# A change to a kernel

A Trainium2 kernel in raw Bass. Each change is traced through the code before it is run; then its result is given, and at the end why.

## The inputs

From the reference program:

~~~python
D_MODEL = 1024
BATCH = 1
SEQ = 512
DEPTH = 1
DEC_BATCH = 8
DEC_SEQ = 16
PAST_LEN = 1024
CHUNK = 64
GLA_BLOCK = 16
EPS = 1e-6
SSD_HEADS = 16
SSD_HEAD_DIM = 64
SSD_INNER = SSD_HEADS * SSD_HEAD_DIM
SSD_GROUPS = 2
SSD_STATE = 128
SSD_CONV = 4
SSD_CONV_DIM = SSD_INNER + 2 * SSD_GROUPS * SSD_STATE
GLA_HEADS = 4
GLA_DK = 128
GLA_DV = 256
GLA_RANK = 16
GLA_TAU = 16.0
ML_HEADS = 4
ML_DK = 256
ML_DV = 256
ML_INNER = ML_HEADS * ML_DV
FFN_HIDDEN = -(-8 * D_MODEL // (3 * 256)) * 256
IN_SPLITS = (SSD_INNER, SSD_CONV_DIM, SSD_HEADS,
             GLA_HEADS * GLA_DK, GLA_HEADS * GLA_DK, GLA_HEADS * GLA_DV,
             GLA_HEADS * GLA_DV, GLA_RANK,
             ML_HEADS * ML_DK, ML_HEADS * ML_DK, ML_INNER,
             ML_HEADS, ML_HEADS, ML_INNER,
             3 * D_MODEL)
IN_DIM = sum(IN_SPLITS)
kernel_name = 'gated_parallel_ssd_gla_mlstm_stream_step'
~~~

The reference program's inputs, by name, type and shape:

~~~text
x_prompt: float32 [1, 512, 1024]
x_sample: float32 [8, 16, 1024]
c_prompt: float32 [1, 1024]
c_sample: float32 [8, 1024]
state_ssd_conv: float32 [1, 8, 3, 1536]
state_ssd: float32 [1, 8, 16, 64, 128]
state_gla: float32 [1, 8, 4, 128, 256]
state_mlstm_c: float32 [1, 8, 4, 256, 256]
state_mlstm_n: float32 [1, 8, 4, 256]
state_mlstm_m: float32 [1, 8, 4]
w_ada: float32 [1, 1024, 6144]
b_ada: float32 [1, 6144]
g_pre_mix: float32 [1, 1024]
g_post_mix: float32 [1, 1024]
g_pre_ffn: float32 [1, 1024]
g_post_ffn: float32 [1, 1024]
w_in: float32 [1, 1024, 12840]
ssd_conv_w: float32 [1, 4, 1536]
ssd_conv_b: float32 [1, 1536]
ssd_dt_bias: float32 [1, 16]
ssd_a_log: float32 [1, 16]
ssd_d: float32 [1, 16]
ssd_norm: float32 [1, 1024]
gla_w_gate: float32 [1, 16, 512]
gla_b_gate: float32 [1, 512]
gla_norm: float32 [1, 1024]
ml_b_i: float32 [1, 4]
ml_b_f: float32 [1, 4]
ml_b_o: float32 [1, 1024]
ml_norm: float32 [1, 1024]
b_branch: float32 [1, 3072]
w_br_ssd: float32 [1, 1024, 1024]
w_br_gla: float32 [1, 1024, 1024]
w_br_ml: float32 [1, 1024, 1024]
w_out: float32 [1, 1024, 1024]
w_ffn_gate: float32 [1, 1024, 2816]
w_ffn_up: float32 [1, 1024, 2816]
w_ffn_down: float32 [1, 2816, 1024]
~~~

## The kernel

This version passes the check below. Parts that the changes do not touch are left out, as marked.

~~~python
from contextlib import ExitStack
import numpy as np
import concourse.bass as bass
from concourse import mybir
F32 = mybir.dt.float32
F32R = mybir.dt.float32r
BF16 = mybir.dt.bfloat16
ALU = mybir.AluOpType
ACT = mybir.ActivationFunctionType
AX = mybir.AxisListType.X
P = 128
D = 1024
KT = D // P
SEQ, DEC_B, DEC_S = 512, 8, 16
T = SEQ + DEC_B * DEC_S
NT = T // P
# ... lines 17 to 20 left out
XBC = 1536
# ... lines 22 to 104 left out
ADA_FIRST = 2 * D // CB
ADA_ALL = 6 * D // CB
QUADS = 4
# ... lines 108 to 110 left out
        last = nc.tensor.matmul(acc[j * 32:(j + 1) * 32, :], c_t[:, k, :], w[:, j * CB:(j + 1) * CB],
                                start=(k == 0), stop=(k == KT - 1))
# ... lines 113 to 151 left out
class Projection:
# ... lines 153 to 158 left out
        E = m.sem
# ... lines 160 to 195 left out
        self.blocks, self.free_at, held, at = {}, {}, [None] * 8, None
# ... lines 197 to 254 left out
        before = [k for k in range(n) if self.slot[k] == s]
# ... lines 256 to 277 left out
    def split_lo(self, dve, n, q):
# ... lines 279 to 283 left out
        self.nc.vector.tensor_tensor(lo[:, k, 0:w], raw[:, k, 0:w], hi[:, k, 0:w].bitcast(F32), ALU.subtract
# ... lines 285 to 287 left out
    def block_source(self, n, q):
        if self.chunks[n].how == "down":
            return self.raw[:, self.slot[n]].rearrange("p (k c) w -> p k (c w)", k=2)[:, q, :]
        if q == 2:
            return self.ffn.s1[:].rearrange("p (k c) -> p k c", k=4)
# ... lines 293 to 297 left out
    def block_hi(self, act, n, q):
# ... lines 299 to 301 left out
        if self.chunks[n].how == "wino":
            self.ffn.summed(act, n, q)
        self.nc.scalar.activation(self.block(self.hi, n, q), self.block_source(n, q), ACT.Copy).then_inc(self.hi_done, 1)
    def block_lo(self, dve, n, q):
        if self.chunks[n].how == "wino":
            self.ffn.sum(dve, n, q)
        dve.wait_ge(self.hi_done, self.index[n, q] + 1)
        self.nc.vector.tensor_tensor(self.block(self.lo, n, q), self.block_source(n, q),
                                     self.block(self.hi, n, q).bitcast(F32), ALU.subtract).then_inc(self.lo_done, 1)
# ... lines 311 to 315 left out
    def multiply(self, pe, u):
# ... lines 317 to 326 left out
        if c.how == "down":
            return self.ffn.multiply(pe, self.nth[u], n, x, self.out(u), self.acc_full)
        if c.how == "wino":
            return self.ffn.multiply_quarter(pe, n, x, self.out(u)[:, 0:HALF], self.acc_full)
# ... lines 331 to 362 left out
    def act_unit(self, act, u):
# ... lines 364 to 370 left out
        if u >= 2:
            self.act_store(act, u - 2)
            if self.units[u - 2][1] == 6 and self.how(u - 2) == "wino":
                self.ffn.split_hi(act, 2 * self.chunks[self.units[u - 2][0]].dst + 1, self.units[u - 2][0], 2)
# ... lines 375 to 403 left out
        elif c.how == "wino":
            self.ffn.act_quarter(act, u, n, x, acc[:, 0:HALF], read)
        elif c.how == "up" and x % 2 == 0:
            act.wait_ge(self.acc_full, u + 1)
            self.ffn.gate(act, self.nth[u] // 2, acc[:, 0:HALF], read)
    def act_late(self, act, u):
# ... lines 410 to 416 left out
        elif how == "up" and self.units[u][1] % 2 == 1:
            self.ffn.split_hi(act, self.nth[u] // 2, *self.units[u])
        elif how == "wino" and self.units[u][1] == 6:
            n = self.units[u][0]
            self.ffn.split_hi(act, 2 * self.chunks[n].dst, n, 0)
# ... lines 422 to 436 left out
    def dve_unit(self, dve, u):
# ... lines 438 to 458 left out
        elif c.how == "up" and x % 2 == 1:
            dve.wait_ge(self.acc_full, u + 1)
            self.ffn.up(dve, self.nth[u] // 2, acc[:, 0:HALF], read)
        elif c.how == "wino":
            self.dve_late(dve, u - 1)
            self.dve_last(dve, u - 2)
            self.ffn.dve_quarter(dve, u, n, x, acc[:, 0:HALF], read)
        elif c.how == "down":
            self.dve_late(dve, u - 1)
            self.dve_last(dve, u - 2)
            self.ffn.add(dve, u, self.nth[u], x, acc, read)
        if u and c.how not in ("wino", "down"):
            self.dve_late(dve, u - 1)
    def dve_late(self, dve, u):
# ... lines 473 to 475 left out
        elif how == "up" and self.units[u][1] % 2 == 1:
            self.ffn.split_lo(dve, self.nth[u] // 2, *self.units[u])
    def dve_last(self, dve, u):
        n, x = self.units[u]
        if self.how(u) == "wino" and x == 6:
            for half in range(2):
                self.ffn.split_lo(dve, 2 * self.chunks[n].dst + half, n, 2 * half)
# ... lines 483 to 516 left out
class Head(Stage):
# ... lines 518 to 528 left out
        self.bias, self.rows = m.sb("bias", [P, CB]), m.sb("rows", [P, CB])
# ... lines 530 to 536 left out
        E = self.m.sem
# ... lines 538 to 555 left out
    def act_start(self, act):
        E, nc = self.m.sem, self.nc
        act.wait_ge(E("c_in"), 32)
        nc.scalar.activation(self.c_silu[:], self.c_rows[:], ACT.Silu).then_inc(E("silu"), 1)
        for t in range(NT + 1):
# ... lines 561 to 564 left out
            if t:
                for q in range(2):
                    act.wait_ge(E("tr"), 2 * (t - 1) + q + 1)
                    nc.scalar.activation(self.xt[:, 4 * q:4 * q + 4, (t - 1) * P:t * P],
                                         self.mx[:, 2 * ((t - 1) % 2) + q, :].rearrange("p (k c) -> p k c", k=4), ACT.Copy
                                         ).then_inc(E("turned"), 1)
# ... lines 571 to 573 left out
        for part, k in self.ORDER:
# ... lines 575 to 586 left out
        E, nc, stat = self.m.sem, self.nc, self.stat
# ... lines 588 to 595 left out
    def dve_start(self, dve):
        E, nc = self.m.sem, self.nc
# ... lines 598 to 608 left out
        nc.vector.tensor_tensor(self.rows[:], self.proj.acc[:, 1], self.bias[:], ALU.add).then_inc(E("rows"), 1)
# ... lines 610 to 621 left out
        for n, (part, k) in enumerate(self.ORDER):
# ... lines 623 to 634 left out
            nc.vector.tensor_tensor(self.lo[at], self.xt[at], self.hi[at].bitcast(F32), ALU.subtract).then_inc(E("lo"), 1)
# ... lines 636 to 643 left out
    def pe_start(self, pe):
        E, nc = self.m.sem, self.nc
# ... lines 646 to 651 left out
        for t in range(NT):
            pe.wait_ge(E("xs"), t + 1)
            for q in range(2):
                if t >= 2:
                    pe.wait_ge(E("turned"), 2 * (t - 2) + q + 1)
# ... lines 657 to 667 left out
        pe.wait_ge(E("turned"), 2 * NT)
# ... lines 669 to 680 left out
class Convolution(Stage):
# ... lines 682 to 684 left out
    STEPS = [("conv", c) for c in range(XBC // P + 2)]
# ... lines 686 to 690 left out
        self.rows, self.bias_rows = early_rows[0:NR, 0:XBC], early_rows[0:8 * KT, XBC:XBC + P]
# ... lines 692 to 699 left out
        E = m.sem
# ... lines 701 to 784 left out
        at = self.bank(c) * 512
# ... lines 786 to 795 left out
        at = self.bank(c) * 512
# ... lines 797 to 818 left out
class Ssd(Stage):
# ... lines 820 to 822 left out
    STEPS = ([("prep", k) for k in (0, 4, 1, 2, 3)]
# ... lines 824 to 852 left out
        rows = lambda ap: ap.rearrange("(c a) (g j h) q n -> a g c (h q) j n", a=2, g=G, h=2)
# ... lines 854 to 863 left out
        E = self.m.sem
# ... lines 865 to 874 left out
        E = self.m.sem
# ... lines 876 to 878 left out
        E, kind = self.m.sem, step[0]
# ... lines 880 to 913 left out
        E, nc = self.m.sem, self.nc
# ... lines 915 to 925 left out
        E, i, g = self.m.sem, gi // 2, gi % 2
# ... lines 927 to 931 left out
        E, nc, sm, kind = self.m.sem, self.nc, self.sm, step[0]
# ... lines 933 to 980 left out
        E, i = self.m.sem, qi // 4
# ... lines 982 to 984 left out
        for part, da in enumerate((self.da_hi[:].bitcast(F32), self.da_lo[:])):
# ... lines 986 to 988 left out
        E = self.m.sem
# ... lines 990 to 995 left out
        part = self.w[:, g, 4 * half:4 * half + 4, :]
# ... lines 997 to 999 left out
        E, i, g = self.m.sem, gi // 2, gi % 2
# ... lines 1001 to 1005 left out
        E, i, g = self.m.sem, gi // 2, gi % 2
# ... lines 1007 to 1014 left out
        E, i, g = self.m.sem, gi // 2, gi % 2
# ... lines 1016 to 1020 left out
        E, i, g = self.m.sem, gi // 2, gi % 2
# ... lines 1022 to 1027 left out
        E = self.m.sem
# ... lines 1029 to 1033 left out
    def dve(self, dve, step):
        E, nc, sm, kind = self.m.sem, self.nc, self.sm, step[0]
# ... lines 1036 to 1043 left out
        elif step == ("prep", 4):
# ... lines 1045 to 1054 left out
            nc.vector.tensor_tensor(self.da_lo[:], sm[:, self.DA], self.da_hi[:].bitcast(F32), ALU.subtract)
# ... lines 1056 to 1066 left out
        elif step == ("prep", 2):
            dve.wait_ge(E("last"), 1)
            nc.vector.tensor_tensor(sm[:, self.TA], self.sums(1), sm[:, self.AC], ALU.subtract).then_inc(E("tail"), 1)
# ... lines 1070 to 1126 left out
        E, nc = self.m.sem, self.nc
# ... lines 1128 to 1137 left out
        E, nc, sq = self.m.sem, self.nc, self.sq[:, i % 2]
# ... lines 1139 to 1143 left out
        E, kind = self.m.sem, step[0]
# ... lines 1145 to 1155 left out
        E, nc = self.m.sem, self.nc
# ... lines 1157 to 1164 left out
        for part in range(2):
# ... lines 1166 to 1168 left out
        E, i, g = self.m.sem, gi // 2, gi % 2
# ... lines 1170 to 1181 left out
        E, nc, sm, kind = self.m.sem, self.nc, self.sm, step[0]
# ... lines 1183 to 1276 left out
class Gla(Stage):
# ... lines 1278 to 1281 left out
    STEPS = ([("gate", k) for k in range(3)] + [("ln", 0)]
# ... lines 1283 to 1305 left out
        rows = lambda ap: ap.rearrange("(c a) h k v -> a h k c v", a=2)
# ... lines 1307 to 1323 left out
        E = self.m.sem
# ... lines 1325 to 1329 left out
        E, s, tok = self.m.sem, i % 2, slice(i * P, (i + 1) * P)
# ... lines 1331 to 1335 left out
        E, s, tok = self.m.sem, i % 2, slice(i * P, (i + 1) * P)
# ... lines 1337 to 1345 left out
        E = self.m.sem
# ... lines 1347 to 1349 left out
        E, kind = self.m.sem, step[0]
# ... lines 1351 to 1386 left out
        E = self.m.sem
# ... lines 1388 to 1394 left out
        E, nc, kind = self.m.sem, self.nc, step[0]
# ... lines 1396 to 1433 left out
        E, nc, sq = self.m.sem, self.nc, self.sq
# ... lines 1435 to 1438 left out
    def pool(self, pool, step):
        E, nc, kind, W = self.m.sem, self.nc, step[0], self.W
        if kind == "tile":
            for i, t in self.active(step):
                n = self.NL[i]
                if t <= n + 1:
# ... lines 1445 to 1450 left out
                    if t < n:
# ... lines 1452 to 1454 left out
                        nc.gpsimd.tensor_tensor(e[:, :, 0, :], r, b[:, :, 0, :], ALU.subtract)
                        nc.gpsimd.tensor_tensor(e[:, :, 1, :], b[:, :, 1, :], r, ALU.subtract)
                    elif t == n:
                        nc.gpsimd.tensor_copy(e, bc)
                    else:
# ... lines 1460 to 1462 left out
                        nc.gpsimd.tensor_tensor(self.flat(e).rearrange("p (n w) -> p n w", w=w), end, b, ALU.subtract)
# ... lines 1464 to 1469 left out
        E, nc, n = self.m.sem, self.nc, self.NL[i]
# ... lines 1471 to 1490 left out
        E, nc, n = self.m.sem, self.nc, self.NL[i]
# ... lines 1492 to 1502 left out
        E = self.m.sem
# ... lines 1504 to 1513 left out
    def dve(self, dve, step):
        E, nc, kind, H = self.m.sem, self.nc, step[0], self.H
# ... lines 1516 to 1524 left out
        elif kind == "ln":
            for t in range(NT):
                dve.wait_ge(E("ln"), t + 1)
                nc.vector.scalar_tensor_tensor(self.la[:, t], self.la[:, t], 0.0, self.tmp_la[:, t], ALU.min,
                                               ALU.subtract).then_inc(E("la"), 1)
# ... lines 1530 to 1575 left out
        E, nc, kind, H, V = self.m.sem, self.nc, step[0], self.H, self.V
# ... lines 1577 to 1604 left out
        E, nc, n, H = self.m.sem, self.nc, self.NL[i], self.H
# ... lines 1606 to 1661 left out
class Mlstm(Stage):
# ... lines 1663 to 1668 left out
    STEPS = ([("gate", 0), ("gate", 1)]
# ... lines 1670 to 1700 left out
        rows = lambda ap: ap.rearrange("(c e) h (a p) k -> e h c p a k", e=2, p=P)
        self.c_rows, self.c_new_rows = rows(c_in), rows(out_sample[0])
    def over(self, eng):
        E = self.m.sem
# ... lines 1705 to 1710 left out
        E, s, tok = self.m.sem, i % 2, slice(i * P, (i + 1) * P)
# ... lines 1712 to 1715 left out
        E = self.m.sem
# ... lines 1717 to 1729 left out
        E = self.m.sem
# ... lines 1731 to 1733 left out
        E, kind, H = self.m.sem, step[0], self.H
# ... lines 1735 to 1784 left out
        E = self.m.sem
# ... lines 1786 to 1793 left out
        E, nc, kind, H = self.m.sem, self.nc, step[0], self.H
# ... lines 1795 to 1857 left out
        E, nc, sq = self.m.sem, self.nc, self.sq
# ... lines 1859 to 1871 left out
        E, nc, sm = self.m.sem, self.nc, self.sm[:, i % 2]
# ... lines 1873 to 1887 left out
        E = self.m.sem
# ... lines 1889 to 1897 left out
    def dve(self, dve, step):
        E, nc, kind, H = self.m.sem, self.nc, step[0], self.H
        if step == ("gate", 0):
# ... lines 1901 to 1910 left out
            nc.vector.scalar_tensor_tensor(self.gt[:, :, H:2 * H], self.gt[:, :, H:2 * H], 0.0, self.gt2[:, 2], ALU.min,
                                           ALU.subtract).then_inc(E("lf"), 1)
        elif step == ("gate", 1):
# ... lines 1914 to 1916 left out
            nc.vector.tensor_tensor(self.u[:], self.gt[:, :, 0:H], sums, ALU.subtract)
            dve.drain().then_inc(E("u"), 1)
        elif kind == "src":
# ... lines 1920 to 1928 left out
            nc.vector.tensor_tensor(sm[:, self.WI, :], sm[:, self.MI, :], sm[:, self.G, :], ALU.subtract)
            nc.vector.tensor_scalar(sm[:, self.F, :], sm[:, self.G, :], -1.0, None, ALU.mult)
            dve.drain().then_inc(E("neg_g"), 1)
        elif kind == "wts":
# ... lines 1933 to 1937 left out
            nc.vector.tensor_tensor(ends[:, 2, :], ends[:, 0, :], ends[:, 1, :], ALU.subtract)
# ... lines 1939 to 2020 left out
        E, nc, kind, H, mx = self.m.sem, self.nc, step[0], self.H, self.mx
# ... lines 2022 to 2158 left out
class AdaRest(Stage):
    NG = (ADA_ALL - ADA_FIRST) // QUADS
    NB = 4
    STEPS = [("ada", n) for n in range((ADA_ALL - ADA_FIRST) // QUADS * KT)] + [("cols", 0)]
# ... lines 2163 to 2168 left out
        self.rows = m.sb("rows", [P, self.NG, CB])
# ... lines 2170 to 2201 left out
    def turned(self, h):
        return self.mx[:, 5 * (1 - h), 256:512].rearrange("p (a k s) -> p a k s", a=2, s=32)
    def quad(self, part, k):
        at = D + part * D + k * P
        return at // QW, (at % QW) // CB, at % CB
    def pe(self, pe, step):
        if step[0] == "cols":
            pe.wait_ge(self.row_done, self.NG)
            for part in range(2):
                if part:
                    pe.wait_ge(self.m.sem("cols_tr"), 1)
                for k in range(KT):
                    g, j, c = self.quad(part, k)
                    rows = slice(32 * j, 32 * j + 32)
                    self.nc.tensor.transpose(self.turned(k // 4)[:, part, k % 4], self.rows[rows, g, c:c + P],
# ... lines 2217 to 2224 left out
    def dve(self, dve, step):
        if step[0] == "cols":
            dve.wait_ge(self.m.sem("cols_tr"), 2)
            for h in range(2):
                k, cols = slice(4 * h, 4 * h + 4), self.turned(h)[:, :, :, 0:NSTREAM]
# ... lines 2230 to 2244 left out
class Small(Stage):
    STEPS = [("small", 0)]
# ... lines 2247 to 2267 left out
class Merge(Stage):
    NB, RING = 3, 4
    STEPS = [("rows", i, t) for i in range(3) for t in range(NT)]
# ... lines 2271 to 2286 left out
        E = self.m.sem
# ... lines 2288 to 2292 left out
        E = self.m.sem
# ... lines 2294 to 2308 left out
        E = self.m.sem
# ... lines 2310 to 2324 left out
        E = self.m.sem
# ... lines 2326 to 2334 left out
    def dve(self, dve, step):
        E = self.m.sem
# ... lines 2337 to 2339 left out
        for k in range(KT):
            at = (slice(None), k, slice(t * P, (t + 1) * P))
            last = self.nc.vector.scalar_tensor_tensor(self.yt[i][1][at],
                                                       self.mx[:, 2 * (n % 2) + k // 4, (k % 4) * P:(k % 4 + 1) * P],
                                                       self.norm_cols[:, i * KT + k:i * KT + k + 1],
                                                       self.yt[i][0][at].bitcast(F32), ALU.mult, ALU.subtract)
# ... lines 2346 to 2353 left out
        E, nc = self.m.sem, self.nc
        i, c = nth // 16, nth % 16
        at = (slice(None), c // 2, slice((c % 2) * HALF, (c % 2 + 1) * HALF))
# ... lines 2357 to 2368 left out
        at = (slice(None), c // 2, slice((c % 2) * HALF, (c % 2 + 1) * HALF))
        return self.acts[0][at], self.acts[1][at], self.merged[at]
    def split_hi(self, act, nth):
        E = self.m.sem
# ... lines 2373 to 2376 left out
    def split_lo(self, dve, nth):
        E = self.m.sem
        hi, lo, src = self.split(nth)
        dve.wait_ge(E("m_hi"), nth - 32 + 1)
        self.nc.vector.tensor_tensor(lo, src, hi.bitcast(F32), ALU.subtract).then_inc(E("m_lo"), 1)
class Norm(Stage):
    STEPS = [(k, t) for t in range(NT) for k in ("root", "sum", "scale", "turn")]
# ... lines 2384 to 2406 left out
    def load_res(self, sp, t):
        E = self.m.sem
        if t:
            sp.wait_ge(E("x1"), t)
        sp.dma_start(self.res[:], self.x_rows(t)).then_inc(E("res_in"), 16)
    def sp(self, sp, step):
        E, (kind, t) = self.m.sem, step
# ... lines 2414 to 2416 left out
        elif kind == "sum":
            if t + 1 < NT:
                self.load_res(sp, t + 1)
            else:
                sp.wait_ge(E("x1"), NT)
# ... lines 2422 to 2431 left out
    def act(self, act, step):
        E, nc, (kind, t) = self.m.sem, self.nc, step
        if kind == "root":
            act.drain()
            nc.scalar.activation(self.junk[:], self.mix[:, t % 2], ACT.Square, accum_out=self.stat[:, t, 0:1])
            act.drain().then_inc(E("squared"), 1)
        elif kind == "sum":
            act.wait_ge(E("x1"), t + 1)
            nc.scalar.activation(self.junk[:], self.mix[:, t % 2], ACT.Square, accum_out=self.stat[:, t, 3:4])
            act.drain().then_inc(E("squared"), 1)
        elif kind == "turn":
            for q in range(2):
                act.wait_ge(E("moved"), 2 * t + q + 1)
                nc.scalar.activation(self.acts[0][:, 4 * q:4 * q + 4, t * P:(t + 1) * P],
                                     self.part(t, q), ACT.Copy).then_inc(E("hi"), 1)
    def part(self, t, q):
        return self.yf[:, 4 * q:4 * q + 4, t * P:(t + 1) * P]
    def pool(self, pool, step):
        E, nc, (kind, t) = self.m.sem, self.nc, step
        if step == ("root", 0):
            pool.wait_ge(self.proj.merge.m.sem("m_lo"), 16)
            nc.gpsimd.memset(self.power[:], -0.5)
            pool.drain()
        if kind in ("root", "sum"):
            a, eps = (0, 4 * EPS) if kind == "root" else (3, EPS)
            pool.wait_ge(E("squared"), 2 * t + (kind == "sum") + 1)
            nc.gpsimd.tensor_scalar(self.stat[:, t, a + 1:a + 2], self.stat[:, t, a:a + 1], 1.0 / D, eps, ALU.mult, ALU.add)
            pool.drain()
            nc.gpsimd.tensor_tensor(self.stat[:, t, a + 2:a + 3], self.stat[:, t, a + 1:a + 2], self.power[:], ALU.pow
                                    ).then_inc(E("root"), 1)
    def dve(self, dve, step):
        E, nc, (kind, t) = self.m.sem, self.nc, step
        if kind == "sum":
            if t == 0:
                dve.wait_ge(self.proj.mo_bias_in, 64)
                for v in range(2):
                    nc.vector.tensor_tensor(self.gate[:, v], self.gate[:, v], self.g_rows[:], ALU.mult)
                dve.drain()
            mix = self.mix[:, t % 2]
            dve.wait_ge(E("root"), 2 * t + 1)
            nc.vector.scalar_tensor_tensor(mix, mix, self.stat[:, t, 2:3], self.gate[:, 0 if t < NPT else 1], ALU.mult,
                                           ALU.mult)
            dve.drain()
            dve.wait_ge(E("res_in"), 16 * (t + 1))
            nc.vector.tensor_tensor(mix, mix, self.res[:], ALU.add).then_inc(E("x1"), 1)
        elif kind == "scale":
            dve.wait_ge(E("root"), 2 * t + 2)
            if t:
                dve.wait_ge(E("tr"), 2 * t)
            nc.vector.tensor_scalar(self.h[:], self.mix[:, t % 2], self.stat[:, t, 5:6], None, ALU.mult).then_inc(E("h"), 1)
        elif kind == "turn":
            n = 1 if t < NPT else DEC_B
            s = slice(0, 1) if t < NPT else slice(1, NSTREAM)
            split = lambda ap: ap.rearrange("p (k s c) -> p k s c", k=4, s=n)
            own = lambda q: self.part(t, q).rearrange("p k (s c) -> p k s c", s=n)
            wide = lambda part, q: self.mod_cols[:, part, 4 * q:4 * q + 4, s].unsqueeze(3).to_broadcast([P, 4, n, P // n])
            for q in range(2):
                dve.wait_ge(E("tr"), 2 * t + q + 1)
                nc.vector.tensor_tensor(own(q), split(self.mx[:, 2 * (t % 2) + q, :]), wide(1, q), ALU.mult
                                        ).then_inc(E("tr_read"), 1)
                dve.drain()
                nc.vector.tensor_tensor(own(q), own(q), wide(0, q), ALU.add
                                        ).then_inc(E("moved"), 1)
            for q in range(2):
                at = (slice(None), slice(4 * q, 4 * q + 4), slice(t * P, (t + 1) * P))
                dve.wait_ge(E("hi"), 2 * t + q + 1)
                nc.vector.tensor_tensor(self.acts[1][at], self.part(t, q),
                                        self.acts[0][at].bitcast(F32), ALU.subtract).then_inc(E("lo"), 1)
    def pe(self, pe, step):
        E, nc, (kind, t) = self.m.sem, self.nc, step
        if kind != "turn":
            return
        pe.wait_ge(E("h"), t + 1)
        for q in range(2):
            if t >= 2:
                pe.wait_ge(E("tr_read"), 2 * (t - 2) + q + 1)
            for k in range(4):
                last = nc.tensor.transpose(self.mx[:, 2 * (t % 2) + q, k * P:(k + 1) * P],
                                           self.h[:, (4 * q + k) * P:(4 * q + k + 1) * P], self.ident)
            last.then_inc(E("tr"), 1)
    def ready(self, pe, x):
# ... lines 2513 to 2519 stand in the diff
    def __init__(self, nc, m, norm, mod, g_post, y_rows, proj):
        self.nc, self.m, self.norm, self.mod, self.g_post, self.y_rows, self.proj = nc, m, norm, mod, g_post, y_rows, proj
        proj.read += [m.sem("read%d" % b) for b in range(2, 8)]
        self.t_hi, self.t_lo = m.sb("t_hi", [P, 4, 4, HALF], F32R), m.sb("t_lo", [P, 4, 4, HALF], F32R)
        self.total = m.sb("total", [P, NT, D])
        self.fs, self.s1, self.temps = (proj.f0, norm.f1), proj.s1, norm.temps
        self.sg, self.f = norm.sg, proj.mo_bias[:, 0:2 * HALF].rearrange("p (s t) -> p s t", s=2)
        spare = [c for c in proj.chunks if c.how == "down"][-2]
        self.spare = proj.chunks.index(spare)
        self.gate_rows = proj.raw[:, proj.slot[self.spare]].rearrange("p (v k) c -> p v (k c)", v=2)
        self.gp = norm.h
        raw = proj.raw[:, 1 - proj.slot[self.spare]].rearrange("p (v k) c -> p v (k c)", v=2)
        yf, temps = norm.yf[:].rearrange("p k t -> p (k t)"), self.temps[:].rearrange("p a c -> p (a c)")
        self.x1 = [yf[:, 0:D], yf[:, D:2 * D], raw[:, 0], raw[:, 1], temps[:, 8 * HALF - D:]]
    def over(self, eng):
        pass
    def sp(self, sp, step):
        if step[0] == "start":
            self.sp_start(sp)
        elif step[0] == "x1":
            self.norm.x1_stored(sp, NT)
            sp.wait_ge(self.proj.acc_full, self.proj.first[self.spare + 1] + 1)
            for t in range(NT):
                sp.dma_start(self.x1[t], self.norm.x1_rows[t * P:(t + 1) * P, :]).then_inc(self.m.sem("x1_in%d" % t), 16)
        elif step[0] == "last":
            self.sp_tile(sp, step[1])
    def gate(self, act, k, acc, read):
        E = self.m.sem
        if k >= 2:
            act.wait_ge(E("product"), k - 1)
        self.nc.scalar.activation(self.sg[:, k % 2], acc, ACT.Silu).then_inc(read, 1)
        act.drain().then_inc(E("silu"), 1)
    def up(self, dve, k, acc, read):
        E = self.m.sem
        dve.wait_ge(E("silu"), k + 1)
        if k >= 2:
            dve.wait_ge(E("f_hi"), k - 1)
        self.nc.vector.tensor_tensor(self.f[:, k % 2], acc, self.sg[:, k % 2], ALU.mult).then_inc(read, 1)
        dve.drain().then_inc(E("product"), 1)
    def place(self, part, n, x):
        j = self.proj.chunks[n].dst
        half = x // 2
        return self.fs[(j // 2) % 2][:, part, j % 2, half * HALF:(half + 1) * HALF]
    def product(self, k, n, x):
        return self.f[:, k % 2] if self.proj.chunks[n].how == "up" else self.temps[:, self.F1 if x // 2 else self.F0]
    def split_hi(self, act, k, n, x):
        E = self.m.sem
        j = self.proj.chunks[n].dst
        act.wait_ge(E("product"), k + 1)
        if j == 2:
            act.wait_ge(E("t_lo"), 4)
        if j >= 4:
            act.wait_ge(E("down"), 10 * (j // 2 - 1))
        self.nc.scalar.activation(self.place(0, n, x), self.product(k, n, x), ACT.Copy).then_inc(E("f_hi"), 1)
    def split_lo(self, dve, k, n, x):
        E = self.m.sem
        dve.wait_ge(E("f_hi"), k + 1)
        self.nc.vector.tensor_tensor(self.place(1, n, x), self.product(k, n, x), self.place(0, n, x).bitcast(F32),
                                     ALU.subtract).then_inc(E("f_lo"), 1)
    def sum(self, dve, n, q):
        E, nc, proj = self.m.sem, self.nc, self.proj
        X = lambda i, l: proj.quarter(n, i, l)
        if q == 0:
            dve.wait_ge(proj.loaded[proj.slot[n]], proj.load_count[n])
            nc.vector.tensor_tensor(proj.block_source(n, 2), X(1, 0), X(1, 1), ALU.add).then_inc(E("sums"), 1)
            dve.drain()
            nc.vector.tensor_tensor(X(1, 0), X(0, 0), X(1, 0), ALU.subtract).then_inc(E("sums"), 1)
        elif q == 3:
            dve.drain()
            nc.vector.tensor_tensor(X(0, 0), X(1, 1), X(1, 0), ALU.subtract).then_inc(E("sums"), 1)
        elif q == 4:
            dve.drain()
            nc.vector.tensor_tensor(X(0, 1), X(0, 1), X(0, 0), ALU.subtract).then_inc(E("sums"), 1)
    def summed(self, act, n, q):
        made = {2: 1, 4: 3, 5: 4, 6: 4}.get(q)
        if made:
            act.wait_ge(self.m.sem("sums"), 4 * (self.proj.chunks[n].dst - self.FIRST) + made)
    def multiply_quarter(self, pe, n, x, out, acc_full):
        nc, (hi, lo) = self.nc, self.norm.acts
        whi, wlo = self.proj.block(self.proj.hi, n, x), self.proj.block(self.proj.lo, n, x)
# ... lines 2600 to 2604 left out
        else:
            part = {2: 0, 4: 2, 6: 1, 3: 3}[x]
            pe.wait_ge(self.m.sem("t_lo"), part + 1)
            ahi, alo = self.t_hi[:, part], self.t_lo[:, part]
# ... lines 2609 to 2613 left out
    def act_quarter(self, act, u, n, x, acc, read):
        E, nc, w = self.m.sem, self.nc, self.proj.chunks[n].dst - self.FIRST
        if x == 1:
            if w:
                act.wait_ge(E("quarter"), 3 * (w - 1) + 2)
            else:
                act.wait_ge(E("t_lo"), 4)
# ... lines 2621 to 2630 left out
        E, nc, proj, w = self.m.sem, self.nc, self.proj, self.proj.chunks[n].dst - self.FIRST
        bank, free = lambda q: proj.unit_out(n, q), lambda q: proj.read[WINO_BANK[q]]
        add = lambda out, a, b: nc.vector.tensor_tensor(self.temps[:, out], a, self.temps[:, b], ALU.add)
        if x == 1:
            dve.wait_ge(free(1), proj.rank[u] + 1)
            add(self.G0, bank(0), self.P1).then_inc(free(0), 1)
            dve.drain().then_inc(E("quarter"), 1)
        elif x == 4:
            dve.wait_ge(proj.acc_full, u + 1)
            add(self.U, bank(4), self.P1).then_inc(free(4), 1)
            dve.drain().then_inc(E("quarter"), 1)
            add(self.W, bank(2), self.U)
            dve.drain()
        elif x == 5:
            dve.wait_ge(proj.acc_full, u + 1)
            add(self.G1, bank(5), self.W).then_inc(free(5), 1)
            dve.drain().then_inc(E("quarter"), 1)
        elif x == 6:
            dve.wait_ge(proj.acc_full, u + 1)
            add(self.V, bank(6), self.U).then_inc(free(6), 1)
            dve.drain()
            add(self.F0, bank(3), self.V).then_inc(free(3), 1)
            add(self.F1, bank(2), self.V).then_inc(free(2), 1)
            dve.drain()
            for half in range(2):
                dve.wait_ge(E("silu"), 2 * (w + self.FIRST) + half + 1)
                f = self.temps[:, self.F0 + half]
                nc.vector.tensor_tensor(f, f, self.temps[:, self.G0 + half], ALU.mult)
                dve.drain().then_inc(E("product"), 1)
    def multiply(self, pe, nth, n, x, out, acc_full):
        E, nc = self.m.sem, self.nc
        i, t, c = nth // 10, x // 2, x % 2
        pe.wait_ge(E("f_lo"), 4 * (i + 1))
        tok, col = slice(t * P, (t + 1) * P), slice(c * CB, (c + 1) * CB)
        f = self.fs[i % 2]
        for k in range(2):
            whi, wlo = (self.proj.block(part, n, k)[:, col] for part in (self.proj.hi, self.proj.lo))
            held = x < self.HELD
            nc.tensor.matmul(out, f[:, 0, k, tok], wlo, start=(k == 0 and not (held and i)), stop=False)
            nc.tensor.matmul(out, f[:, 1, k, tok], whi, start=False, stop=False)
            last = nc.tensor.matmul(out, f[:, 0, k, tok], whi, start=False,
                                    stop=(k == 1 and (not held or i == self.NG // 2 - 1)))
        last.then_inc(acc_full, 1)
    def add(self, dve, u, nth, x, acc, read):
        E, nc = self.m.sem, self.nc
        if nth == 0:
            self.norm.x1_stored(dve, NT)
        final = nth >= self.NG // 2 * 10 - 10
        part = self.total[:, x // 2, (x % 2) * CB:(x % 2 + 1) * CB]
        if x < self.HELD and not final:
            return
        dve.wait_ge(self.proj.acc_full, u + 1)
        if x < self.HELD:
            nc.vector.tensor_copy(part, acc).then_inc(read, 1)
        elif nth < 10:
            nc.vector.tensor_copy(part, acc).then_inc(read, 1)
        else:
            nc.vector.tensor_tensor(part, part, acc, ALU.add).then_inc(read, 1)
        if x == 9:
            dve.drain().then_inc(E("down"), 10)
        if final:
            dve.drain().then_inc(E("tile"), 1)
            if x % 2 == 1:
                self.gated(dve, x // 2)
    def pe(self, pe, step):
        pass
    def sp_start(self, sp):
        E = self.m.sem
        sp.wait_ge(self.proj.lo_done, self.proj.index[self.spare, 1] + 1)
        sp.dma_start(self.gp[:], rows_of(self.g_post, P)).then_inc(E("gate_in"), 16)
        for v in range(2):
            load_modulation(sp, self.gate_rows[:, v, :], self.mod, 5, E("gate_in"), v == 1)
    def dve_start(self, dve):
        dve.wait_ge(self.m.sem("gate_in"), 48)
        for v in range(2):
            self.nc.vector.tensor_tensor(self.gate_rows[:, v], self.gate_rows[:, v], self.gp[:], ALU.mult)
        dve.drain()
    T_PARTS = ((0, 0), (0, 1), (1, 1), (1, 0))
    def t_part(self, k):
        l, half = self.T_PARTS[k]
# ... lines 2711 to 2729 stand in the diff
        if step[0] != "last":
            return
        t = step[1]
        E, nc, stat = self.m.sem, self.nc, self.norm.stat
        for c in range(2):
            col = slice(c * CB, (c + 1) * CB)
            act.wait_ge(E("tile"), 2 * t + c + 1)
            nc.scalar.activation(self.temps[:].rearrange("p a c -> p (a c)")[:, col], self.total[:, t, col], ACT.Square, scale=D ** -0.5,
                                 accum_out=stat[:, t, c:c + 1])
            act.drain().then_inc(E("squared"), 1)
    def pool(self, pool, step):
        if step[0] != "last":
            return
        t = step[1]
        E, nc, stat = self.m.sem, self.nc, self.norm.stat
        pool.wait_ge(E("squared"), 2 * t + 1)
        nc.gpsimd.tensor_scalar(stat[:, t, 3:4], stat[:, t, 0:1], 1.0, EPS, ALU.mult, ALU.add)
        pool.drain()
        pool.wait_ge(E("squared"), 2 * t + 2)
        nc.gpsimd.tensor_tensor(stat[:, t, 4:5], stat[:, t, 3:4], stat[:, t, 1:2], ALU.add)
        pool.drain()
        nc.gpsimd.tensor_tensor(stat[:, t, 2:3], stat[:, t, 4:5], self.norm.power[:], ALU.pow).then_inc(E("root"), 1)
    def dve(self, dve, step):
        t = step[1]
        E, nc, y = self.m.sem, self.nc, self.total[:, t]
        if step[0] == "turned":
            return self.dve_turned(dve, t)
        if step[0] == "rows":
            return self.dve_start(dve)
        if step[0] != "last":
            return
        dve.wait_ge(E("root"), t + 1)
        dve.wait_ge(E("x1_in%d" % t), 16)
        for c in range(2):
            col = slice(c * CB, (c + 1) * CB)
            nc.vector.scalar_tensor_tensor(y[:, col], self.slot(t)[:, col], self.norm.stat[:, t, 2:3],
                                           self.x1[t][:, col], ALU.mult, ALU.add).then_inc(E("y"), 1)
    def slot(self, t):
        return self.norm.junk[:] if t % 2 else self.gp[:]
    def gated(self, dve, t):
        if t >= 2:
            dve.wait_ge(self.m.sem("y"), 2 * (t - 1))
        self.nc.vector.tensor_tensor(self.slot(t), self.total[:, t], self.gate_rows[:, 0 if t < NPT else 1], ALU.mult)
        dve.drain()
    def sp_tile(self, sp, t):
        E = self.m.sem
        for c in range(2):
            col = slice(c * CB, (c + 1) * CB)
            sp.wait_ge(E("y"), 2 * t + c + 1)
            sp.dma_start(self.y_rows(t)[:, col], self.total[:, t, col]).then_inc(E("stored"), 16)
def spread(plan, stage, steps, units):
    done = 0
    for n, u in enumerate(units):
        plan.append((None, u))
        upto = (n + 1) * len(steps) // len(units)
        plan += [(stage, step) for step in steps[done:upto]]
        done = upto
def lead(plan, stage, units):
    for n, u in enumerate(units):
        plan.append((None, u))
        if n == len(units) - 3:
            plan.append((stage, "early"))
def layer(nc, products, consts, masks, act_hi, act_lo, proj, a, outs, c_t, mod, scratch, shared, x_rows, y_rows):
    pt, pm, gt, ys = scratch
    small_cm, small_tm, br_bias, norm_cols, g_cols, mod_cols, pre_cols, mods, table, x, xt, early_rows = shared
    sems = Ctx(nc, products, "mx_")
    mx = products.enter_context(nc.psum_tensor("mx", [P, 6, 512], F32))
    first = lambda how, k=0: proj.first[[n for n, c in enumerate(proj.chunks) if c.how == how][k]]
    u_small, u_z = first("small"), first("silu_tm")
    u_qk, u_gv = first("copy_cm"), first("copy_tm")
    u_gr, u_mq = u_gv + 20, first("copy_cm", 4)
    u_mv, u_mo, u_br, u_merge, u_out = first("copy_tm", 4), first("bias_tm"), first("gate_cm"), first("merge"), first("out")
    u_up = first("up")
    where = {}
    def landed(kinds, last, name):
        def wait(sp):
            proj.landed(sp, kinds, last)
            assert where["u"] >= last + 1, (name, where["u"], last)
        return wait
    with ExitStack() as keep:
        early, opening = SharedSems(sems, "shared", 68), SharedSems(sems, "opening", 40)
        late, last, second = early.again(), early.again(), opening.again()
        area = lambda stack, tag, shared=None, single=(): Area(nc, stack, sems, tag, shared, single)
        k = area(keep, "kp_")
        x_tm, b_tm, bc_cm = k.sb("x_tm", [P, NT, D]), k.sb("b_tm", [P, NT, 2 * SSD_N]), k.sb("bc_cm", [P, 4, T])
        with ExitStack() as own:
            conv = Convolution(nc, area(own, "cv_", early), consts, mx, (x_tm, b_tm, bc_cm, br_bias, norm_cols, g_cols, pre_cols),
                               (a["b_branch"][0], a["ssd_norm"][0], a["gla_norm"][0], a["ml_norm"][0],
                                a["g_pre_ffn"][0], a["g_pre_mix"][0]),
                               (a["state_ssd_conv"][0].rearrange("b r n -> (b r) n"), a["ssd_conv_w"][0],
                                a["ssd_conv_b"][0]), (outs[2][0, 0], outs[8][0]),
                               early_rows, proj.mo_bias[:, 4 * P:4 * P + Convolution.NC * Convolution.NR].rearrange(
                                   "p (c r) -> p c r", c=Convolution.NC))
            ada = AdaRest(nc, area(own, "ar_", early), consts, mx, c_t, a["w_ada"], a["b_ada"], mod, mod_cols, g_cols,
                          opening.handles[-2:])
            small = Small(nc, area(own, "sl_", early), consts, mx, small_cm, small_tm, u_small + 1, proj)
        with ExitStack() as own:
            ssd = Ssd(nc, area(own, "ss_", early, ("st_out",)), consts, masks, mx, (x_tm, b_tm, bc_cm), small_tm, pm,
                      (a["ssd_dt_bias"][0], a["ssd_a_log"][0], a["ssd_d"][0]), a["state_ssd"][0], outs[3][0, 0],
                      outs[9][0], ys[0], landed(("tm",), u_z + 20, "z"))
    with ExitStack() as own:
        gla = Gla(nc, area(own, "gl_", second, ("s_out0", "s_out1", "s_out2", "s_out3")), consts, mx, small_cm, pt, pm, a["gla_w_gate"][0], a["gla_b_gate"][0],
                  a["state_gla"][0], outs[4][0, 0], outs[10][0], ys[1], landed(("tm", "cm"), u_gv + 20, "gv"),
                  landed(("tm",), u_gr + 20, "gr"))
    with ExitStack() as own:
        mlstm = Mlstm(nc, area(own, "ml_", late, ("pc_out", "c_out0", "c_out1", "c_out2")), consts, masks, mx, small_tm, pt, pm, a["ml_b_i"][0], a["ml_b_f"][0],
                      a["state_mlstm_c"][0], a["state_mlstm_n"][0], a["state_mlstm_m"][0], [o[0, 0] for o in outs[5:8]],
                      [o[0] for o in outs[11:14]], ys[2], landed(("tm", "cm"), u_mv + 20, "mv"),
                      landed(("tm",), u_mo + 20, "mo"))
    with ExitStack() as own:
        merge = Merge(nc, area(own, "mg_"), consts, mx, ys, gt, norm_cols, (act_hi, act_lo), proj, u_merge)
    with ExitStack() as own:
        area(own, "no_").sb("yt", [P, 2, KT, T])
        norm = Norm(nc, area(own, "no_", last), consts, mx, mod, a["g_post_mix"][0], x_rows, mod_cols, (act_hi, act_lo),
                    proj, ys[0])
    with ExitStack() as own:
        ffn = Ffn(nc, area(own, "ff_", last, ("stored",)), norm, mod, a["g_post_ffn"][0], y_rows, proj)
    with ExitStack() as own:
        head = Head(nc, area(own, "hd_", opening), consts, mx, proj, conv, (act_hi, act_lo), c_t, table, masks(None),
                    a["table"], (a["c_prompt"], a["c_sample"]), x_rows, a["w_ada"], a["b_ada"], mods,
                    proj.mo_bias[:, 0:4 * P].rearrange("p (j c) -> p j c", c=P), x, xt)
    conv.PREV = ada.PREV = (head,)
    ssd.PREV, gla.PREV, mlstm.PREV, merge.PREV, norm.PREV = (conv, ada, small), (ssd,), (gla,), (mlstm,), (merge,)
    proj.mo_bias_in = sems.sem("mo_bias")
    proj.head, proj.conv, proj.merge, proj.norm, proj.ffn, proj.mx = head, conv, merge, norm, ffn, mx
    plan = [(ada, "early")]
    for u in range(u_z):
        plan.append((None, u))
        n, x = proj.units[u]
        if proj.how(u) == "conv" and x % 2:
            plan.append((conv, conv.STEPS[proj.chunks[n].dst + x // 2]))
        if 5 <= u < 22:
            plan.append((ada, ada.STEPS[u - 5]))
    n_conv = sum(s is conv for s, _ in plan)
    rest = conv.STEPS[n_conv:]
    for k, s in enumerate(rest):
        plan += [(None, u_z + k), (conv, s)]
    plan.append((small, small.STEPS[0]))
    u_ssd = u_z + len(rest)
    split = ssd.STEPS.index(("b", 0, 0)) + 1
    spread(plan, ssd, ssd.STEPS[:split], range(u_ssd, u_qk + 2))
    spread(plan, ssd, ssd.STEPS[split:], range(u_qk + 2, u_gr - 1))
    lead(plan, gla, range(u_gr - 1, u_gr + 4))
    spread(plan, gla, gla.STEPS, range(u_gr + 4, u_mo - 1))
    split = mlstm.STEPS.index(("head", 0, 3)) + 1
    lead(plan, mlstm, range(u_mo - 1, u_mo + 4))
    spread(plan, mlstm, mlstm.STEPS[:split], range(u_mo + 4, u_br + 2))
    spread(plan, mlstm, mlstm.STEPS[split:], range(u_br + 2, u_merge - 12))
    lead(plan, merge, range(u_merge - 12, u_merge - 8))
    spread(plan, merge, merge.STEPS[:NT], range(u_merge - 8, u_merge))
    spread(plan, merge, merge.STEPS[NT:2 * NT], range(u_merge, u_merge + 14))
    spread(plan, merge, [], range(u_merge + 14, u_merge + 16))
    spread(plan, merge, merge.STEPS[2 * NT:], range(u_merge + 16, u_merge + 30))
    spread(plan, merge, [], range(u_merge + 30, u_out))
    for u in range(u_out, len(proj.units)):
        plan.append((None, u))
        v = u - u_out - 3
        plan += [(norm, s) for k, s in enumerate(norm.STEPS) if v == 4 * (k // 4) + k % 4]
# ... lines 2888 to 2894 stand in the diff
    early_starts = [s for s, x in plan if x == "early"]
    def enter(eng, stage):
        stage.begin(eng)
        if stage in (mlstm, norm):
            eng.wait_ge(sems.sem("cleared"), 1 if stage is mlstm else 2)
    def turn(eng, stage, step, go):
        if step == stage.STEPS[0]:
            enter(eng, stage)
        go(eng, step)
    def recycle(pool, stage):
        stage.begin(pool)
        for sem in early.handles:
            pool.sem_clear(sem)
        pool.drain().then_inc(sems.sem("cleared"), 1)
    def close(eng, stage, step):
        if step == stage.STEPS[-1]:
            stage.end(eng)
    with nc.Block() as block:
        @block.scalar
        def _(act):
            head.act_start(act)
            for stage, x in plan:
                if stage is None:
                    proj.act_unit(act, x)
                elif x != "early":
                    turn(act, stage, x, stage.act)
                    close(act, stage, x)
        @block.vector
        def _(dve):
            head.dve_start(dve)
            for stage, x in plan:
                if stage is None:
                    proj.dve_unit(dve, x)
                elif x != "early":
                    turn(dve, stage, x, stage.dve)
                    close(dve, stage, x)
        @block.gpsimd
        def _(pool):
            head.pool_start(pool)
            for stage, x in plan:
                if x == "early":
                    if stage is mlstm:
                        recycle(pool, stage)
                elif stage is not None:
                    if stage is ssd and x == stage.STEPS[0]:
                        stage.begin(pool)
                        for sem in opening.handles:
                            pool.sem_clear(sem)
                        pool.drain()
                    if stage is norm and x == stage.STEPS[0]:
                        recycle(pool, stage)
                        for sem in opening.handles:
                            pool.sem_clear(sem)
                        pool.drain()
                    turn(pool, stage, x, stage.pool)
                    close(pool, stage, x)
        @block.tensor
        def _(pe):
            head.pe_start(pe)
            for stage, x in plan:
                if stage is None:
                    proj.multiply(pe, x)
                elif x != "early":
                    turn(pe, stage, x, stage.pe)
                    close(pe, stage, x)
        @block.sync
        def _(sp):
            head.sp_start(sp)
            for stage, x in plan:
                if stage is None:
                    where["u"] = x
                    proj.sp_unit(sp, x)
                else:
                    if x == "early":
                        enter(sp, stage)
                        stage.sp(sp, stage.STEPS[0])
                        if stage is ada:
                            continue
                    elif x != stage.STEPS[0] or stage not in early_starts:
                        turn(sp, stage, x, stage.sp)
                    if stage is merge and x == merge.STEPS[NT]:
# ... lines 2976 to 2978 left out
            sp.wait_ge(ffn.m.sem("stored"), 32 * NT)
# ... lines 2980 to 2999 left out
    at, pairs = {}, FF // P
# ... lines 3001 to 3006 left out
        rows = a["w_ffn_down"][0][2 * i * P:2 * (i + 1) * P, :].rearrange("(k p) n -> p k n", p=P)
# ... lines 3008 to 3080 left out
~~~

## The check

Each version is built for the chip and then run in the instruction-level simulator with its race detector on. The run must end, and the outputs must be finite and agree with the reference within bounds. A version can fail by a data race, a semaphore race, a deadlock, NaN or inf, wrong values, a read of memory that it has not written, or a refusal by the build. The simulator fills memory that was never written with NaN and refuses most reads of bytes that still belong to an earlier tile.

## Change 1, to the kernel above

~~~diff
--- before.py
+++ after.py
@@ -2513,7 +2513,7 @@
         pe.wait_ge(self.m.sem("lo"), 2 * 3 if x // 2 == 0 else 2 * NT)
 class Ffn(Stage):
     NG = FF // P
-    STEPS = [("turned", k) for k in range(4)] + [("start", 0), ("rows", 0), ("x1", 0)] + [("last", t) for t in range(NT)]
+    STEPS = [("turned", k) for k in range(5)] + [("start", 0), ("rows", 0), ("x1", 0)] + [("last", t) for t in range(NT)]
     FIRST = 3
     P1, U, V, W, G0, G1, F0, F1 = range(8)
     HELD = 3
@@ -2711,19 +2711,23 @@
         return self.norm.yf[:, 4 * l:4 * l + 4, half * HALF:(half + 1) * HALF]
     def act_turned(self, act, k):
         E = self.m.sem
+        if k == 4:
+            return
         act.wait_ge(self.proj.acc_full, self.proj.first[self.proj.first_of("up")])
         act.wait_ge(E("t"), k + 1)
         self.nc.scalar.activation(self.t_hi[:, k], self.t_part(k), ACT.Copy).then_inc(E("t_hi"), 1)
     def dve_turned(self, dve, k):
         E, part = self.m.sem, self.t_part
-        a, b = ((1, 0), (2, 1), (2, 0), (3, 2))[k]
         if k == 0:
             dve.wait_ge(self.norm.m.sem("hi"), 2 * NT)
-        dve.drain()
-        self.nc.vector.tensor_tensor(part(k), part(a), part(b), ALU.subtract).then_inc(E("t"), 1)
-        dve.wait_ge(E("t_hi"), k + 1)
-        self.nc.vector.tensor_tensor(self.t_lo[:, k], part(k), self.t_hi[:, k].bitcast(F32), ALU.subtract
-                                     ).then_inc(E("t_lo"), 1)
+        if k < 4:
+            a, b = ((1, 0), (2, 1), (2, 0), (3, 2))[k]
+            dve.drain()
+            self.nc.vector.tensor_tensor(part(k), part(a), part(b), ALU.subtract).then_inc(E("t"), 1)
+        if k:
+            dve.wait_ge(E("t_hi"), k)
+            self.nc.vector.tensor_tensor(self.t_lo[:, k - 1], part(k - 1), self.t_hi[:, k - 1].bitcast(F32), ALU.subtract
+                                         ).then_inc(E("t_lo"), 1)
     def act(self, act, step):
         if step[0] == "turned":
             return self.act_turned(act, step[1])
@@ -2888,7 +2892,7 @@
         v = u - len(proj.units) + 10
         at = {"turned": u_up, "start": proj.first[ffn.spare] + 1, "rows": proj.first[ffn.spare] + 6,
               "x1": proj.first[ffn.spare + 1]}
-        plan += [(ffn, s) for s in ffn.STEPS if (v == min(2 * s[1] + 3, 9) if s[0] == "last" else u == at[s[0]] + ((3, 4, 6, 8)[s[1]] if s[0] == "turned" else 0))]
+        plan += [(ffn, s) for s in ffn.STEPS if (v == min(2 * s[1] + 3, 9) if s[0] == "last" else u == at[s[0]] + ((3, 4, 6, 8, 10)[s[1]] if s[0] == "turned" else 0))]
     assert [u for s, u in plan if s is None] == list(range(len(proj.units)))
     for stage in (conv, ada, small, ssd, gla, mlstm, merge, norm, ffn):
         assert [x for s, x in plan if s is stage and x != "early"] == list(stage.STEPS), stage
~~~

### Trace

1. The diff, hunk by hunk.
- `STEPS`: the `("turned", k)` steps of `Ffn` go from four to five.
- `act_turned`: returns at k == 4; otherwise it waits on `t` and increments `t_hi` as before.
- `dve_turned`: step k makes `part(k)` in `norm.yf` (k < 4) and then writes `t_lo[:, k - 1]` (k >= 1). The wait on `t_hi` becomes `k`, and the `t_lo` increment moves one step later.
- plan: the turned steps sit at `u_up` + (3, 4, 6, 8, 10). No tile, bank, dtype or shape changes.

2. Plan membership. The index `(3, 4, 6, 8, 10)[s[1]]` reaches s[1] = 4 with five entries. The plan grows by ascending u, so the assertion that the planned steps equal `list(stage.STEPS)` sees turned 0..4, then start, rows, x1 and last. `act` and `dve` route turned steps. `Ffn.pe` passes, and `pool` and `sp` ignore turned steps. The build assertion holds.

3. Does the late subtraction read changed data? The writes are part(0) = p1 - p0, part(1) = p2 - p1, part(2) = p2 - p0, part(3) = p3 - p2. Step k writes only `part(k)`, while the delayed operation reads `part(k - 1)`, and `T_PARTS` gives four disjoint (l, half) regions. At k = 1 the reads are part(0) and `t_hi[:, 0]`; at k = 4 they are part(3) and `t_hi[:, 3]`. No value that the delayed subtraction reads is overwritten among these steps.

4. Same-engine ordering. The Trainium skill's VectorE page says that the implicit pipeline flush does not make a same-engine read-after-write safe. For k = 1..3, `dve.drain()` precedes the new subtraction, which covers the earlier part writes. For the late operation, `dve.wait_ge(E("t_hi"), k)` needs ACT's k-th copy, which waited for `t` >= k, the completion of the write of part(k - 1). That chain orders both operands, at k = 4 too, where there is no drain.

5. Counts. `t` rises to 1..4 in steps 0..3, `t_hi` to 1..4, and `t_lo` to 1..4 in steps 1..4. Readers in `multiply_quarter` wait for `part + 1`, and increment number part + 1 still belongs to `t_lo[:, part]`. The semaphore values keep their meaning; only the position of each increment in the DVE stream moves.

6. Who waits for `t_lo` = 4, and from where? `split_hi` has `if j == 2: act.wait_ge(E("t_lo"), 4)`, and `act_quarter` at x == 1 of the first wino chunk waits for 4 too. In the old plan the fourth increment came in turned 3, right after unit `u_up`+8. It now comes in turned 4, right after unit `u_up`+10, because each plan pass appends `(None, u)` before the ffn steps for u.

7. Which units belong to j == 2? `gate` runs for even x and `up` for odd x, each over one HALF, and `half = x // 2` takes two values, so an up chunk has four units, x = 0..3. With k = `nth // 2`, j = 0 and j = 1 share k = 0..3; j = 2 has k = 4, 5. The first wino chunk, dst 3 (`FIRST = 3`), uses k = 2 * 3 = 6, which agrees. If up chunks are adjacent, the units of j = 2 are `u_up`+8..+11, and k = 4 finishes with the odd unit `u_up`+9.

8. Could a ten-unit down chunk stand between j = 1 and j = 2 and push those units to +18? The chunk order is built in left-out lines, so the printed uses must decide. `Ffn.__init__` takes the second-last down chunk as `spare`. Step x1 waits for the first unit of chunk `spare + 1`, then overwrites the other raw slot with x1 rows. That suits a `spare + 1` that is the final down chunk, since a chunk still to be loaded would need the slot. Final pair i = 10 needs j = 20 and 21, so j = 20 and 21 precede down 9: down 9 trails by a full pair. `if j >= 4: act.wait_ge(E("down"), 10 * (j // 2 - 1))` matches: down 0 is needed only by j = 4. The two `fs` buffers suit that lag as well. If down 0 trails as well, it comes after j = 2, and the three up chunks are adjacent.

9. DVE near there. Unit `u_up`+9 (x = 1, k = 4): `self.ffn.up(...)` waits for `silu` >= 5 and `f_hi` >= 3, then drains and raises `product` to 5. Neither wait involves `t_lo`. Unit `u_up`+10 (x = 2, how "up"): the x odd branch is skipped, and then `if u and c.how not in ("wino", "down"): self.dve_late(dve, u - 1)` runs. For `u_up`+9, `dve_late` calls `split_lo(dve, 4, ...)`, whose first line is `dve.wait_ge(E("f_hi"), k + 1)`, that is, `f_hi` >= 5.

10. Who makes `f_hi` = 5? Only `split_hi` increments it, once per k in order, so the fifth is ACT's call with k = 4. Its chunk has j = 2, so it first waits for `t_lo` >= 4. At that point DVE has run turned 0 (+3), 1 (+4), 2 (+6) and 3 (+8), and `t_lo` stands at 3. The fourth increment is in turned 4, later in DVE's program than the blocked `split_lo`.

11. Can any other instruction close the gap? The printed `t_lo` increment is in `dve_turned` alone. Where ACT's `act_late` sits is irrelevant, because its wait cannot be met from any position. DVE executes its stream in program order, and the skill describes its queue as strict FIFO, so turned 4 cannot pass the wait. The cycle is: DVE waits for `f_hi` 5, ACT waits for `t_lo` 4, and `t_lo` 4 is queued behind the DVE wait.

12. The same check at the old position. Turned 3 at +8 gave `t_lo` = 4 before unit +9, so `split_hi` for k = 4 passed and `f_hi` reached 5. Moving the last subtraction to +8 or +9 territory is not what the new tuple does; +10 falls just after the `dve_late` of +10.

13. Weighing. The data flow of the delayed subtraction is ordered and its values are unchanged, so races and wrong values have no support. The two-engine cycle depends on adjacent up chunks, which the spare and down waits support although the chunk list is left out; given that, it occurs on every schedule. The forecast is a deadlock at unit `u_up`+10 between `split_lo` on DVE and `split_hi` on ACT.

Verdict before the run: it deadlocks (chance of passing: 6 in 100).

### Result

The version deadlocked.

~~~text
DeadlockException: Deadlock detected!
simulate(): machine quiescent with 9 timeline(s) still parked — deadlock:
  Core 0: ACT waits for DVE, DVE waits for ACT.
  Core 0: ACT is stuck at I-2570 (Activation, kernel.py:2573): mx_shared19 (Sem138) is 3 and must be >= 4. DVE I-6067 (TensorTensor, kernel.py:2729) would add 1, but comes 1 instruction after I-6065, where DVE is stuck.
  Core 0: DVE is stuck at I-6065 (TensorTensor, kernel.py:2577): mx_shared15 (Sem134) is 4 and must be >= 5. ACT I-2570 (Activation, kernel.py:2573) would add 1, but ACT is stuck at it; 39 more instructions would add to it.
  Core 0: PL is stuck at I-7864 (TensorScalarPtr, kernel.py:2750): mx_shared24 (Sem143) is 0 and must be >= 1. ACT I-3293 (Drain, just before kernel.py:2741) would add 1, but comes 472 instructions after I-2570, where ACT is stuck; 9 more instructions would add to it.
  Core 0: SP is stuck at I-21356 (DMACopy, kernel.py:262): pj_lo_done (Sem101) is 142 and must be >= 149. DVE I-6078 (TensorTensor, kernel.py:309) would add 1, but comes 8 instructions after I-6065, where DVE is stuck; 152 more instructions would add to it.
  Core 0: PE is stuck at I-17809 (EventSemaphore, just before kernel.py:2669): pj_read0 (Sem107) is 150 and must be >= 151. ACT I-2573 (Activation, kernel.py:2550) would add 1, but comes 2 instructions after I-2570
~~~

## Trying a fix

Step 10 found it. ACT I-2570 is `split_hi` with k = 4, Sem138 is `t_lo` at 3; DVE I-6065 is `split_lo` with k = 4, Sem134 is `f_hi` at 4. I-6067 is turned 4, whose place 10 must become 9.

~~~diff
--- before.py
+++ after.py
@@ -2893,5 +2893,5 @@
         at = {"turned": u_up, "start": proj.first[ffn.spare] + 1, "rows": proj.first[ffn.spare] + 6,
               "x1": proj.first[ffn.spare + 1]}
-        plan += [(ffn, s) for s in ffn.STEPS if (v == min(2 * s[1] + 3, 9) if s[0] == "last" else u == at[s[0]] + ((3, 4, 6, 8, 10)[s[1]] if s[0] == "turned" else 0))]
+        plan += [(ffn, s) for s in ffn.STEPS if (v == min(2 * s[1] + 3, 9) if s[0] == "last" else u == at[s[0]] + ((3, 4, 6, 8, 9)[s[1]] if s[0] == "turned" else 0))]
     assert [u for s, u in plan if s is None] == list(range(len(proj.units)))
     for stage in (conv, ada, small, ssd, gla, mlstm, merge, norm, ffn):
~~~

Turned 4 then precedes the `dve_late` of unit `u_up`+10. It waits only for `t_hi` 4, which ACT raises in turned 3 at +8, so `t_lo` 4 can release `split_hi`. The drain in `up` at +9 still separates the third and fourth `t_lo` increments, and the gate drains at +4, +6 and +8 separate those of `t_hi`. Counts stay the same. The remaining risk is a second fault that the deadlock hid, perhaps in left-out lines. Chance of passing: 93 in 100.

The patched version passed the check.

The run confirms that the forecast held: with step 4 at `u_up`+9 the check passes and no second fault shows. The patched version was not run on a chip. The patch cures the fault and drops no wait. It keeps the delayed subtraction in all four parts and gives up one unit of distance, between turned 3 and turned 4.

## Why change 1 failed

An increment may be moved later in an engine's stream only as far as the first wait in that stream which needs it, directly or through another engine. In the original kernel, turned 3 at +8 raised `t_lo` to 4 before the `split_lo` that depends on it, and this place alone protected the pair of waits.

The rule comes from code and message; the Trainium skill's TensorE page adds that VectorE and ScalarE queues are strict FIFO, so a chip would hang too (not run).

The trace in hindsight. The forecast of a deadlock was right, and steps 9 to 11 decided it. Step 8 rested on the left-out chunk list, inferring from the spare and down waits that the three up chunks are adjacent; the result supports it, since the block falls at the fifth `f_hi`. The message's "39 more instructions" also fits: 5 + 39 = 44, two for each of 22 values of j. Step 12's account of the old position agrees with the code.

To carry over. When a change moves a semaphore increment later in an engine's stream, check that no wait which that engine reaches before the new place needs the delayed increment, directly or through other engines.
